# A change to a kernel

A Trainium2 kernel in Tile for eight cores. Each change is traced through the code before it is run; then its result is given, and at the end why.

## The inputs

From the reference program:

~~~python
D_MODEL = 1024
BATCH = 1
SEQ = 512
DEPTH = 1
CTX_LEN = 256
GRID_W = 64
GLA_HEADS = 4
GLA_DK = 128
GLA_DV = 256
GLA_RANK = 16
GLA_TAU = 16.0
GLA_CHUNK = 64
GLA_QK = GLA_HEADS * GLA_DK
GLA_V = GLA_HEADS * GLA_DV
RET_HEADS = 4
RET_DK = 128
RET_DV = 256
RET_CHUNK = 128
RET_QK = RET_HEADS * RET_DK
RET_V = RET_HEADS * RET_DV
ROPE_BASE = 10000.0
N_GROUPS = 4
EXPERTS_PER_GROUP = 8
N_EXPERTS = N_GROUPS * EXPERTS_PER_GROUP
TOP_K = 2
EXPERT_FF = 256
MOE_BLOCK = 128
NORM_EPS = 1e-6
IN_SPLITS = (GLA_QK, GLA_QK, GLA_V, GLA_V, GLA_RANK, GLA_RANK,
             RET_QK, RET_QK, RET_V, RET_V, D_MODEL, D_MODEL)
IN_WIDTH = sum(IN_SPLITS)
kernel_name = 'hybrid_gla_retention_hmoe_dit_block'
_drawn_inputs = setup_float32
def setup_float32(seed: int = 0) -> dict:
    key = jax.random.key(0)
    ks = jax.random.split(key, 24)
    def nrm(k, shape, scale):
        return jax.random.normal(k, shape, jnp.float32) * scale
    D = D_MODEL
    return {
        'x': nrm(ks[0], (BATCH, SEQ, D), 1.0),
        'c': nrm(ks[1], (BATCH, D), 1.0),
        'ctx': nrm(ks[2], (BATCH, CTX_LEN, D), 1.0),
        'c_ctx': nrm(ks[3], (D,), 1.0),
        'w_ada': nrm(ks[4], (DEPTH, D, 6 * D), D ** -0.5),
        'b_ada': nrm(ks[5], (DEPTH, 6 * D), 0.02),
        'norm_mix': 1.0 + nrm(ks[6], (DEPTH, D), 0.05),
        'norm_ffn': 1.0 + nrm(ks[7], (DEPTH, D), 0.05),
        'w_in': nrm(ks[8], (DEPTH, D, IN_WIDTH), D ** -0.5),
        'gla_lr_w': nrm(ks[9], (DEPTH, 2, GLA_RANK, GLA_QK), GLA_RANK ** -0.5),
        'gla_lr_b': nrm(ks[10], (DEPTH, 2, GLA_QK), 0.1),
        'gla_norm': 1.0 + nrm(ks[11], (DEPTH, GLA_DV), 0.05),
        'w_branch_gla': nrm(ks[12], (DEPTH, GLA_V, D), GLA_V ** -0.5),
        'w_branch_ret': nrm(ks[13], (DEPTH, RET_V, D), RET_V ** -0.5),
        'w_out': nrm(ks[14], (DEPTH, D, D), D ** -0.5),
        'w_router_group': nrm(ks[15], (DEPTH, D, N_GROUPS), D ** -0.5),
        'b_router_group': nrm(ks[16], (DEPTH, N_GROUPS), 0.01),
        'w_router_expert': nrm(ks[17], (DEPTH, D, N_EXPERTS), D ** -0.5),
        'b_router_expert': nrm(ks[18], (DEPTH, N_EXPERTS), 0.01),
        'w_expert_gate': nrm(ks[19], (DEPTH, N_EXPERTS, D, EXPERT_FF), D ** -0.5),
        'w_expert_up': nrm(ks[20], (DEPTH, N_EXPERTS, D, EXPERT_FF), D ** -0.5),
        'w_expert_down': nrm(ks[21], (DEPTH, N_EXPERTS, EXPERT_FF, D), EXPERT_FF ** -0.5),
        'norm_final': 1.0 + nrm(ks[22], (D,), 0.05),
    }
def setup_float32(seed=0):
    import zlib
    import numpy as np
    out = dict(_drawn_inputs(seed))
    spreads = {}
    factors = {'b_router_group': 5.789, 'b_router_expert': 2.854, 'gla_lr_b': 2.741}
    for name, (base, spread) in spreads.items():
        noise = np.random.default_rng([zlib.crc32(name.encode()), seed]).standard_normal(out[name].shape)
        drawn = base * np.exp(spread * noise) if base else spread * noise
        out[name] = __import__('jax').numpy.asarray(drawn.astype(out[name].dtype))
    for name, factor in factors.items():
        out[name] = (out[name] * factor).astype(out[name].dtype)
    return out
def setup_inputs():
    return {k: jnp.asarray(v).astype(jnp.bfloat16) for k, v in setup_float32(0).items()}
~~~

## The kernel

This version passes the check below. Parts that the changes do not touch are left out, as marked.

~~~python
import math
from contextlib import ExitStack
import ml_dtypes
import numpy as np
import concourse.bass as bass
from concourse import mybir
BF = mybir.dt.bfloat16
F32 = mybir.dt.float32
U16 = mybir.dt.uint16
F16 = mybir.dt.float16
ACT = mybir.ActivationFunctionType
ALU = mybir.AluOpType
AX = mybir.AxisListType
GROUPS = [list(range(8))]
EPS = 1e-6
def input_shard_spec():
    return {}
def _tables():
    p = np.arange(128)
    f = np.zeros((128, 320), np.float32)
    f[:, 0:128] = np.eye(128)
    same = (p[:, None] // 64 == p[None, :] // 64) & (p[:, None] % 32 == p[None, :] % 32)
    f[:, 128:256] = same / 1024.0
    f[:, 256:320] = (p[:, None] // 64 * 32 + p[:, None] % 32 == p[None, 0:64]) / 1024.0
    b = np.zeros((128, 1412), np.float32)
    b[:, 0:128] = np.eye(128)
    perm = np.zeros((128, 128))
    for m in range(128):
        if m % 64 < 32:
            perm[m + 32, m] = -1.0
        else:
            perm[m - 32, m] = 1.0
    b[:, 128:256] = perm
    b[:, 256:384] = p[:, None] < p[None, :]
    b[:, 384:512] = p[None, :] < p[:, None]
    for m in range(128):
        b[m // 32 % 2, 1156 + m] = 1.0
        b[2 + m // 32 % 2, 1284 + m] = 1.0
    b[0:32, 512:640] = p[0:32, None] == p[None, :] % 32
    for v in range(4):
        for m in range(128):
            o = 4 * v + 2 * (m // 32 % 2)
            b[o:o + 2, 640 + v * 128 + m] = 1.0
    for c in range(4):
        b[4 + 2 * c:6 + 2 * c, 1152 + c] = 1.0
    rope = np.zeros((2, 128, 2, 512), np.float32)
    rope[0, :, 0, :] = 1.0
    t = np.arange(512)
    inv = 10000.0 ** (-np.arange(32, dtype=np.float32) / 32)
    for m in range(128):
        pos = (t // 64) if m < 64 else (t % 64)
        ang = pos.astype(np.float32) * inv[m % 32]
        rope[1, m, 0, :] = np.cos(ang)
        rope[1, m, 1, :] = np.sin(ang)
    core = np.zeros((8, 128, 4), np.float32)
    for r in range(8):
        h = r % 4
        if r < 4:
            core[r, :, 0] = 1.0
        else:
            core[r, :, 1] = 1.0
            for d, base in enumerate((-5.0, -5.5)):
                lg = math.log1p(-(2.0 ** (base - h))) * 16.0
                core[r, :, 2 + d] = lg - math.log(-math.expm1(lg))
    io = np.zeros((128, 516), np.float16)
    io[:, 0:512] = np.arange(1, 513)
    io[:, 512:516] = 1 + 128 * np.arange(4)
    return f, b.astype(ml_dtypes.bfloat16), rope.astype(ml_dtypes.bfloat16), core, io
def kernel(tc, ins, outs):
    nc = tc.nc
    with ExitStack() as es:
        _body(tc, nc, ins, outs, es)
def _body(tc, nc, ins, outs, es):
    V, A, P, T, S = nc.vector, nc.scalar, nc.gpsimd, nc.tensor, nc.sync
    keep = es.enter_context(tc.sbuf_pool(name="keep", bufs=1))
    work = es.enter_context(tc.sbuf_pool(name="wk", bufs=2))
    psum = es.enter_context(tc.psum_pool(name="ps", bufs=1))
    cnt = [0]
    SHARE = {
        "x": "m8a", "wa2": "m8a", "weu1": "m8a",
        "hT": "m8b", "H2": "m8b", "R": "m8b", "wvg": "m8c", "wed0": "m8c",
        "oT0": "m8d", "xg": "m8d", "F": "m8d", "oT1": "m8e", "GG": "m8e",
        "wo0": "m8f", "Y": "m8f", "wo1": "m8g", "part": "m8g",
        "xc": "m4a", "sgate": "m4a", "wa1": "m4b", "wm": "m4b", "th": "m4c", "St": "m4c",
        "w_k": "m2a", "hl": "m2a", "w_q": "m2b", "h2": "m2b", "rope": "m2c", "hf": "m2c", "vl": "m2d", "h2T": "m2d", "dg4": "m2d",
        "AT": "m1a", "h2b": "m1a", "lrl": "m1f", "a2h": "m2a", "of": "m1b", "pkc": "m1b", "dg2": "m1b", "shb": "m2c", "lr512": "m1g", "osrc1": "m1g", "lr256": "m1h", "osrc2": "m1h", "oS1": "m1d", "nr4": "m1d", "dum": "m1c", "ysrc": "m1c",
    }
    WTAG = {"da": ("f512", 5), "dm": ("f512", 5), "xx": ("f512", 5), "r0": ("f512", 5), "ru": ("f512", 5), "a2": ("f512", 5),
            "nj": ("sqj", 2), "sqj": ("sqj", 2), "yg": ("f256", 3), "sil": ("f256", 3), "nb": ("f256", 3)}
    def sb(shape, dt=BF, name=None):
        cnt[0] += 1
        n = name or f"t{cnt[0]}"
        return keep.tile(shape, dt, name=n, tag=SHARE.get(n, n))
    kp = sb
    def wk(shape, dt=BF, tag="w"):
        cnt[0] += 1
        tg, bufs = WTAG.get(tag, (tag, 2))
        return work.tile(shape, dt, name=f"{tag}{cnt[0]}", tag=tg, bufs=bufs)
    def ps(shape, dt=F32, tag="ch"):
        cnt[0] += 1
        return psum.tile(shape, dt, name=f"ps{cnt[0]}", tag=tag, bufs={"ch": 4, "kq": 2, "pj": 2}[tag])
    SYNC = mybir.DependencyInfo(mybir.DependencyClass.Sync, mybir.DependencyReason.DATA)
    ORDER = mybir.DependencyInfo(mybir.DependencyClass.NoSync, mybir.DependencyReason.DATA)
    def after(inst, *deps, kind=SYNC):
        for d in deps:
            tc.add_manual_dep(inst.ins, d.ins.name, kind)
        return inst
    chain = []
    def load(out, in_, *deps, lag=4):
        d = S.dma_start(out=out, in_=in_)
        if len(chain) >= lag:
            after(d, chain[-lag])
        after(d, *deps)
        chain.append(d)
        if pend:
            after(S.dma_start(out=pend[0][0], in_=pend[0][1]), d, kind=ORDER)
            pend.pop(0)
        return d
    pend = []
    A.preload_act_table_set("natural_log_exp_and_others")
# ... lines 121 to 129 left out
    A.dma_start(out=ct[:, 0], in_=ins["c"][0].rearrange("(p k) -> p k", k=8))
    A.dma_start(out=ct[:, 1], in_=ins["c_ctx"][:].rearrange("(p k) -> p k", k=8))
    cb = kp([128, 1412], name="cb")
    A.dma_start(out=cb[:, 0:128], in_=d_b[:, 0:128])
    ident = cb[:, 0:128]
    dum = kp([128, 512], name="dum")
    P.memset(dum[:], 0.0)
    def warm(n, *deps):
        p = ps([128, 512], tag="pj")
        for _ in range(n):
            after(T.matmul(p[:], lhsT=dum[:, 0:128], rhs=dum[:], start=True, stop=True), *deps, kind=ORDER)
# ... lines 141 to 152 left out
    x = sb([128, 4, 1024], name="x")
    def xload(i, n=1):
        return S.dma_start(out=x[:, i:i + n], in_=ins["x"][0, i * 128:(i + n) * 128].rearrange("(t p) d -> p t d", p=128))
    xload(0)
# ... lines 157 to 164 left out
    P.memset(eps[:], EPS)
    def rsqrt_a(out, in_, n, scale=1.0):
        t = wk([128, n], F32, tag=f"rs{n}")
        A.activation(out=t[:], in_=in_, func=ACT.Ln, bias=eps[:], scale=scale)
        return A.activation(out=out, in_=t[:], func=ACT.Exp, scale=-0.5)
    def rsqrt(out, in_, n, scale=None):
        t = wk([128, n], F32, tag=f"rs{n}")
        if scale is None:
            V.tensor_scalar(out=t[:], in0=in_, scalar1=EPS, scalar2=None, op0=ALU.add)
        else:
            V.tensor_scalar(out=t[:], in0=in_, scalar1=scale, scalar2=EPS, op0=ALU.mult, op1=ALU.add)
        P.tensor_tensor(out=out, in0=t[:], in1=mhalf[:, 0:n], op=ALU.pow)
    def exchange(dst, src, pat, kind, sizes=None):
        with tc.collective(replica_groups=GROUPS, shared_outs=[dst], sems=1) as cc:
            (recv,) = cc.sems
            n = cc.remote_dma_broadcast_einops(dst, src, remote_sem=recv, **{kind: pat}, **({"sizes": sizes} if sizes else {}))
            cc.wait_inc(recv, n, acquire=[dst])
    ctf = ct[:].rearrange("p a b -> p (a b)")
    ec = sb([128, 16], F32, name="ec")
    A.activation(out=ec[:], in_=ctf, func=ACT.Exp, scale=-1.0)
    V.tensor_scalar(out=ec[:], in0=ec[:], scalar1=1.0, scalar2=None, op0=ALU.add)
    V.reciprocal(ec[:], ec[:])
    scf = sb([128, 2, 8], F32, name="scf")
    V.tensor_tensor(out=scf[:].rearrange("p a b -> p (a b)"), in0=ec[:], in1=ctf, op=ALU.mult)
    sct = sb([128, 4, 8], name="sct")
    V.tensor_copy(sct[:, 0:2], scf[:])
    V.tensor_tensor(out=sct[:, 2:4], in0=scf[:], in1=sct[:, 0:2], op=ALU.subtract)
# ... lines 192 to 200 left out
    V.tensor_tensor(out=a1[:], in0=pa[:, :, 0:2], in1=bt[:].unsqueeze(2).to_broadcast([128, 2, 2]), op=ALU.add)
# ... lines 202 to 211 left out
    ami = V.scalar_tensor_tensor(out=am[:], in0=g16[:, 8:16, :], scalar=1.0, in1=vt[:, 0:8].unsqueeze(2).to_broadcast([128, 8, 2]), op0=ALU.add, op1=ALU.mult)
    def small(out, in_, *deps):
        return after(S.dma_start(out=out, in_=in_), *(deps or (ami,)))
    chain.append(after(xload(2, 2), a1i))
    def wcols(off, n, dst):
        load(dst, w_in[:, bass.ds(off, n)].rearrange("(k p) c -> p k c", p=128), ami)
    wlr = sb([128, 8, 32], name="wlr")
# ... lines 219 to 234 left out
    def build_h(tiles, cc, hT, eng):
# ... lines 236 to 250 left out
        W = nt * 128
# ... lines 252 to 254 left out
                    ptp = ps([128, 2, W], tag=("kq", "pj", "ch", "ch")[k // 2])
                pt = ptp[:, k % 2]
            else:
                pt = ps([128, W], tag=("kq", "pj", "ch", "ch")[k % 4])[:]
# ... lines 259 to 270 left out
    for j in range(2):
        load(wa2[:, 4 * j:4 * j + 4], w_ada[:, bass.ds(2048 + pid * 512, 512)].rearrange("(p k) c -> p k c", k=8)[:, 4 * j:4 * j + 4])
    def late_small(out, in_):
        pend.append((out, in_))
    ba2 = sb([2, 512], name="ba2")
# ... lines 276 to 290 left out
    nr4 = kp([4, 512], name="nr4")
# ... lines 292 to 295 left out
    io = kp([128, 516], F16, name="io")
# ... lines 297 to 304 left out
    for j in range(4):
        load(wo[j // 2][:, 2 * (j % 2):2 * (j % 2) + 2, :], ins["w_out"][0, j * 256:j * 256 + 256].rearrange("(k p) c -> p k c", p=128))
    def expert_load(nm, dst, e):
        load(dst, ins[nm][0, bass.ds(pid + 8 * e, 1)].rearrange("o (k p) c -> p (o k) c", p=128))
    weg = sb([128, 4, 8, 256], name="weg")
    weu = [sb([128, 2, 8, 256], name="weu0"), None]
    wed = [None, sb([128, 2, 2, 1024], name="wed1")]
# ... lines 312 to 320 left out
    V.tensor_scalar(out=gwm[:], in0=pgw[:], scalar1=isg, scalar2=None, op0=ALU.mult)
    bz = sb([128, 2], F32, name="bz")
    V.scalar_tensor_tensor(out=bz[:], in0=vt[:, 8:10], scalar=isg, in1=core[:, 2:4], op0=ALU.mult, op1=ALU.add)
    gn = sb([128, 2], F32, name="gn")
    V.tensor_scalar(out=gn[:], in0=vt[:, 10:12], scalar1=isg, scalar2=isr, op0=ALU.mult, op1=ALU.add)
    def projT(w, h, W, m=128, dep=None, tag="pj"):
        p = ps([m, W], tag=tag)
        for k in range(8):
            mm = T.matmul(p[:], lhsT=w[:, k, :], rhs=h[:, k, :], start=k == 0, stop=k == 7)
            if dep is not None:
                after(mm, dep, kind=ORDER)
        return p
    Eall = [sb([128, 6, 2], F32), sb([128, 6, 2], F32)]
    last_exp = []
    def low_rank(h, W):
        plr = ps([128, W], tag="pj")
        for k in range(2):
            for g in range(4):
                T.matmul(plr[32 * g:32 * g + 32, :], lhsT=wlr[:, 2 * g + k, :], rhs=h[:, 2 * g + k, :], start=k == 0, stop=k == 1)
        lr = sb([128, W], name=f"lr{W}")
        A.copy(lr[:], plr[:])
        return lr
    def decays(lr, W, need_q, at, d):
        n = W // 128
        out = []
# ... lines 346 to 375 left out
    lrl = low_rank(hT, 512)
    lrc = low_rank(hTc, 256)
    dl, dc = [], []
    for d in range(2):
        dl.append(decays(lrl, 512, True, (2, 0), d))
        dc.append(decays(lrc, 256, False, (0, 4), d))
    def ktrans(kk, n, eng):
        p = ps([128, n, 128], BF)
        for i in range(n):
            T.transpose(p[:, i], kk[:, i * 128:i * 128 + 128], ident)
        t = sb([128, n, 128])
        if eng == 0:
            A.copy(t[:], p[:])
        else:
            V.tensor_copy(t[:], p[:])
        return t
    def rope_apply(w, scale):
        p = projT(w, hT, 512, tag="kq")
        t = wk([128, 512], BF, tag="rt")
        A.activation(out=t[:], in_=p[:], func=ACT.Copy)
        r0 = wk([128, 512], F32, tag="r0")
        V.scalar_tensor_tensor(out=r0[:], in0=p[:], scalar=scale, in1=rope[:, 0], op0=ALU.mult, op1=ALU.mult)
        pp = ps([128, 512])
        T.matmul(pp[:], lhsT=cb[:, 128:256], rhs=t[:], start=True, stop=True)
        u = wk([128, 512], F32, tag="ru")
        V.scalar_tensor_tensor(out=u[:], in0=pp[:], scalar=scale, in1=rope[:, 1], op0=ALU.mult, op1=ALU.mult)
        r = sb([128, 512], F32)
        P.tensor_tensor(out=r[:], in0=r0[:], in1=u[:], op=ALU.add)
        return r
    kr = rope_apply(wk_, 1.0)
    qr = rope_apply(wq, 128.0 ** -0.5)
    pa2 = ps([2, 512])
    for k in range(8):
        T.matmul(pa2[:], lhsT=sct[:, 0:3:2, k], rhs=wa2[:, k, :], start=k == 0, stop=False)
    T.matmul(pa2[:], lhsT=cb[0:2, 0:2], rhs=ba2[:], start=False, stop=True)
    a2h = wk([2, 1024], tag="sqj")
    A.copy(a2h[:, 0:512], pa2[:])
    V.tensor_tensor(out=a2h[:, 512:1024], in0=pa2[:], in1=a2h[:, 0:512], op=ALU.subtract)
    a2g = sb([16, 1024], name="a2g")
    exchange(a2g[:], a2h[:], "R p f -> S (R p) f", "repeat")
    weu[1] = sb([128, 2, 8, 256], name="weu1")
    for e in range(2):
        expert_load("w_expert_up", weu[1][:, e], e + 2)
    pk_ = projT(wk_, hTc, 256)
    pk = sb([128, 256], F32, name="pkc")
    A.copy(pk[:], pk_[:])
    kc = []
    for d in range(2):
        t = sb([128, 256])
        V.tensor_tensor(out=t[:], in0=pk[:], in1=dc[d]["ek"][:], op=ALU.mult)
        kc.append(t)
    vc = sb([128, 2, 256], name="vc")
    pvc = ps([128, 2, 256], tag="pj")
    for t in range(2):
        for k in range(8):
            T.matmul(pvc[:, t], lhsT=hTc[:, k, t * 128:t * 128 + 128], rhs=wvg[:, k, 0:256], start=k == 0, stop=k == 7)
    A.copy(vc[:], pvc[:])
    kcT = [ktrans(kc[d], 2, 0) for d in range(2)]
    kk, qq = [], []
    for d in range(2):
        t = sb([128, 512])
        V.tensor_tensor(out=t[:], in0=kr[:], in1=dl[d]["ek"][:], op=ALU.mult)
        kk.append(t)
    for d in range(2):
        t = sb([128, 512])
        P.tensor_tensor(out=t[:], in0=qr[:], in1=dl[d]["eq"][:], op=ALU.mult)
        qq.append(t)
    klT = [ktrans(kk[d], 4, 0) for d in range(2)]
    vl = sb([128, 4, 256], name="vl")
    sgate = sb([128, 4, 256], F32, name="sgate")
    for t in range(2):
        p = ps([128, 2, 256], tag="pj")
        for b in range(2):
            for k in range(8):
                T.matmul(p[:, b], lhsT=hT[:, k, (2 * t + b) * 128:(2 * t + b) * 128 + 128], rhs=wvg[:, k, 0:256], start=k == 0, stop=k == 7)
        A.copy(vl[:, 2 * t:2 * t + 2], p[:])
    Dst = []
    for d in range(2):
        dd = sb([128, 5], F32)
        ef = Eall[d][:].rearrange("p n c -> p (n c)")
        V.tensor_tensor(out=dd[:], in0=ef[:, 1:10:2], in1=ef[:, 2:12:2], op=ALU.mult)
        Dst.append(dd)
    Sin = [{}, {}]
    prev = [None, None]
    for n in range(5):
        for d in range(2):
            pos_ = n if d == 0 else 5 - n
            if d == 0:
                kT, vv, i = (kcT[0], vc, pos_) if pos_ < 2 else (klT[0], vl, pos_ - 2)
                dcol = n
            else:
                kT, vv, i = (kcT[1], vc, pos_ - 4) if pos_ >= 4 else (klT[1], vl, pos_)
                dcol = pos_ - 1
            p = ps([128, 256])
            T.matmul(p[:], lhsT=kT[:, i], rhs=vv[:, i], start=True, stop=prev[d] is None)
            if prev[d] is not None:
                T.matmul(p[:], lhsT=ident, rhs=prev[d][:], start=False, stop=True)
            s = sb([128, 256])
            if d == 0:
                A.activation(out=s[:], in_=p[:], func=ACT.Copy, scale=Dst[d][:, dcol:dcol + 1])
            else:
                V.tensor_scalar(out=s[:], in0=p[:], scalar1=Dst[d][:, dcol:dcol + 1], scalar2=None, op0=ALU.mult)
            prev[d] = s
            if n >= 1:
                Sin[d][n - 1 if d == 0 else 4 - n] = s
    pA = []
    for d in range(2):
        p = ps([128, 4, 128])
        for i in range(4):
            sl = slice(i * 128, i * 128 + 128)
            lastA = T.matmul(p[:, i], lhsT=kk[d][:, sl], rhs=qq[d][:, sl], start=True, stop=True)
        pA.append(p)
    AT = sb([128, 4, 128], name="AT")
    A.copy(AT[:], pA[0][:])
    V.copy_predicated(AT[:], cb[:, 384:512].bitcast(U16).unsqueeze(1).to_broadcast([128, 4, 128]), pA[1][:])
    last_gate = []
    pre18 = after(A.preload_act_table(ACT.Silu), *last_exp, kind=ORDER)
    for t in range(2):
        p = ps([128, 2, 256], tag="pj")
        for b in range(2):
            for k in range(8):
                T.matmul(p[:, b], lhsT=hT[:, k, (2 * t + b) * 128:(2 * t + b) * 128 + 128], rhs=wvg[:, k, 256:512], start=k == 0, stop=k == 7)
        last_gate.append(after(A.activation(out=sgate[:, 2 * t:2 * t + 2], in_=p[:], func=ACT.Silu), pre18, kind=ORDER))
    wed[0] = sb([128, 2, 2, 1024], name="wed0")
    for e in range(2):
        expert_load("w_expert_down", wed[0][:, e], e)
    oTt = [sb([128, 2, 8, 256], name=f"oT{i}") for i in range(2)]
    oT = [oTt[i // 2][:, i % 2] for i in range(4)]
    ysrc = kp([128, 512], name="ysrc")
    osrc = [None] * 4
    order = (1, 2, 0, 3)
# ... lines 507 to 514 left out
        T.matmul(p, lhsT=AT[:, i], rhs=vl[:, i], start=True, stop=False)
        T.matmul(p, lhsT=qq[0][:, sl], rhs=Sin[0][i][:], start=False, stop=False)
        last_po = T.matmul(p, lhsT=qq[1][:, sl], rhs=Sin[1][i][:], start=False, stop=True)
        bs = wk([128, 6], F32, tag="st")
        V.bn_stats(out=bs[:], in_=p)
        V.bn_aggr(out=mv[:, i], in_=bs[:])
    e2 = sb([128, 4], F32, name="e2")
    V.scalar_tensor_tensor(out=e2[:], in0=mv[:, :, 0], scalar=isg, in1=mv[:, :, 0], op0=ALU.mult, op1=ALU.mult)
    V.scalar_tensor_tensor(out=e2[:], in0=e2[:], scalar=EPS, in1=mv[:, :, 1], op0=ALU.add, op1=ALU.add)
    mu = sb([128, 4], F32, name="mu")
    V.tensor_scalar(out=mu[:], in0=mv[:, :, 0], scalar1=isr, scalar2=-1.0, op0=ALU.mult, op1=ALU.mult)
    rso = sb([128, 4], F32, name="rso")
    P.tensor_tensor(out=rso[:], in0=e2[:], in1=mhalf[:], op=ALU.pow)
    nmu = sb([128, 4], F32, name="nmu")
    V.tensor_tensor(out=nmu[:], in0=mu[:], in1=rso[:], op=ALU.mult)
# ... lines 530 to 535 left out
        on = wk([128, 256], BF, tag="on")
        V.tensor_tensor(out=on[:], in0=nb[:], in1=sgate[:, i], op=ALU.mult)
# ... lines 538 to 541 left out
        last_o.append(A.activation(out=o[:, 0], in_=pt[:, 0], func=ACT.Copy, scale=gn[:, 0:1]))
        V.tensor_scalar(out=o[:, 1], in0=pt[:, 1], scalar1=gn[:, 1:2], scalar2=None, op0=ALU.mult)
# ... lines 544 to 547 left out
        last_gate.append(after(A.activation(out=th[:, b], in_=p[:], func=ACT.Tanh, scale=0.5), pre18, kind=ORDER))
    pre6 = after(A.preload_act_table_set("natural_log_exp_and_others"), *last_gate, *last_o, kind=ORDER)
    with tc.collective(replica_groups=GROUPS, shared_outs=[oT[i] for i in range(4)], sems=4) as cc:
        sems = list(cc.sems)
        ns = []
        for n, i in enumerate(order):
            ns.append(cc.remote_dma_broadcast_einops(oT[i], osrc[i][:].rearrange("p b t -> p (b t)"), remote_sem=sems[n], repeat="R p f -> S p R f"))
        for n, i in enumerate(order):
            cc.wait_inc(sems[n], ns[n], acquire=[oT[i]])
    for i in order:
        p = ps([128, 2, 128])
        ov = oT[i].rearrange("p r (b t) -> p (r b) t", t=128)
        for br_i in range(2):
            for k in range(8):
                T.matmul(p[:, br_i], lhsT=wb[:, br_i * 8 + k, :], rhs=ov[:, br_i * 8 + k, :], start=k == 0, stop=k == 7)
        yg = wk([128, 2, 128], F32, tag="yg")
        V.scalar_tensor_tensor(out=yg[:], in0=th[:, :, i * 128:i * 128 + 128], scalar=1.0, in1=p[:], op0=ALU.add, op1=ALU.mult)
        V.tensor_tensor(out=ysrc[:, i * 128:i * 128 + 128], in0=yg[:, 0], in1=yg[:, 1], op=ALU.add)
    yT = kp([128, 8, 64], name="yT")
    exchange(yT[:], ysrc[:].rearrange("p (s t) -> p s t", t=64), "R p S f -> S p R f", "rearrange")
    nf2 = kp([128, 2, 512], name="nf2")
    for v in range(2):
        p = ps([128, 512])
        T.matmul(p[:], lhsT=cb[0:4, 1156 + v * 128:1284 + v * 128], rhs=nr4[:], start=True, stop=True)
        A.copy(nf2[:, v], p[:])
    bc = kp([128, 4, 512], F32, name="bc")
    for v in range(4):
        p = ps([128, 512])
        sel = cb[0:16, 640 + v * 128:768 + v * 128]
        T.matmul(p[:], lhsT=sel, rhs=a2g[:, 0:512], start=True, stop=False)
        T.matmul(p[:], lhsT=sel, rhs=a2g[:, 512:1024], start=False, stop=True)
        if v == 2:
            V.scalar_tensor_tensor(out=bc[:, v], in0=p[:], scalar=1.0, in1=nf2[:, 0], op0=ALU.add, op1=ALU.mult)
        else:
            A.activation(out=bc[:, v], in_=p[:], func=ACT.Copy, scale=0.5 if v == 0 else 1.0)
    wrf = kp([128, 8, 36], F32, name="wrf")
    V.tensor_copy(wrf[:], wr[:])
    brf = kp([1, 36], F32, name="brf")
    V.tensor_copy(brf[:], br[:])
    onef = kp([1, 64], F32, name="onef")
    P.memset(onef[:], 1.0)
    ones = kp([128, 128], name="ones")
    P.memset(ones[:], 1.0)
    pn = ps([128, 8], BF)
    T.transpose(pn[:], nfr[:], ident[0:8, 0:8])
    nfc = sb([128, 8], F32, name="nfc")
    V.tensor_copy(nfc[:], pn[:])
    pc = ps([128, 4, 4])
    for i in range(4):
        for v in range(2):
            T.matmul(pc[:, i], lhsT=a2g[:, v * 512 + i * 128:v * 512 + i * 128 + 128], rhs=cb[0:16, 1152:1156], start=v == 0, stop=v == 1)
    cc4 = sb([128, 2, 2, 4], F32, name="cc4")
    V.tensor_copy(cc4[:], pc[:].rearrange("p i (v h) -> p v h i", v=2))
    A2c = sb([128, 8], F32, name="A2c")
    V.scalar_tensor_tensor(out=A2c[:], in0=cc4[:, 1].rearrange("p h i -> p (h i)"), scalar=1.0, in1=nfc[:], op0=ALU.add, op1=ALU.mult)
    wrm = kp([128, 8, 36], F32, name="wrm")
    V.tensor_tensor(out=wrm[:], in0=wrf[:], in1=A2c[:].unsqueeze(2).to_broadcast([128, 8, 36]), op=ALU.mult)
    shb = sb([128, 8, 64], F32, name="shb")
    V.tensor_copy(shb[:], cc4[:, 0].rearrange("p h i -> p (h i)").unsqueeze(2).to_broadcast([128, 8, 64]))
    pcs = ps([64, 36])
    for k in range(8):
        T.matmul(pcs[:], lhsT=shb[:, k], rhs=wrf[:, k], start=k == 0, stop=False)
    T.matmul(pcs[:], lhsT=onef[:], rhs=brf[:], start=False, stop=True)
    cst = kp([64, 36], F32, name="cst")
    V.tensor_copy(cst[:], pcs[:])
    ph = ps([128, 512])
# ... lines 614 to 619 left out
    V.tensor_tensor(out=hl[:], in0=ph[:], in1=bc[:, 0], op=ALU.mult)
    V.tensor_tensor(out=hl[:], in0=hl[:], in1=xo[:], op=ALU.add)
    jk = wk([128, 512], BF, tag="nj")
    s1 = wk([128, 1], F32, tag="ns")
    A.activation(out=jk[:], in_=hl[:], func=ACT.Square, accum_out=s1[:])
    pf = ps([128, 2])
    T.matmul(pf[:, 0:1], lhsT=fold, rhs=s1[:], start=True, stop=True)
# ... lines 627 to 631 left out
    A.activation(out=rt_[:], in_=pf[0:64, 1:2], func=ACT.Ln, bias=eps[0:64])
    A.activation(out=r2t[:], in_=rt_[:], func=ACT.Exp, scale=-0.5)
    h2 = sb([128, 512], F32, name="h2")
    V.scalar_tensor_tensor(out=h2[:], in0=hl[:], scalar=r2[:], in1=bc[:, 2], op0=ALU.mult, op1=ALU.mult)
    h2b = sb([128, 512], name="h2b")
    V.tensor_tensor(out=h2b[:], in0=h2[:], in1=bc[:, 1], op=ALU.add)
    H2 = sb([128, 8, 512], name="H2")
# ... lines 639 to 650 left out
    lg = sb([64, 36], F32, name="lg")
    V.scalar_tensor_tensor(out=lg[:], in0=pl[:], scalar=r2t[:], in1=cst[:], op0=ALU.mult, op1=ALU.add)
    nm = sb([64, 8], F32, name="nm")
    V.tensor_reduce(out=nm[:, 0:1], in_=lg[:, 0:4], axis=AX.X, op=ALU.max)
    oh = sb([64, 4], F32, name="oh")
    V.tensor_scalar(out=oh[:], in0=lg[:, 0:4], scalar1=nm[:, 0:1], scalar2=None, op0=ALU.is_ge)
    gd = sb([64, 4], F32, name="gd")
    V.tensor_scalar(out=gd[:], in0=lg[:, 0:4], scalar1=nm[:, 0:1], scalar2=None, op0=ALU.subtract)
    eg = sb([64, 4], F32, name="eg")
    x1 = A.activation(out=eg[:], in_=gd[:], func=ACT.Exp, accum_out=nm[:, 2:3])
    se = sb([64, 4, 8], F32, name="se")
    V.tensor_tensor(out=se[:], in0=lg[:, 4:36].rearrange("p (g e) -> p g e", g=4), in1=oh[:].unsqueeze(2).to_broadcast([64, 4, 8]), op=ALU.mult)
    sel = sb([64, 8], F32, name="sel")
    V.tensor_reduce(out=sel[:], in_=se[:].rearrange("p g e -> p e g"), axis=AX.X, op=ALU.add)
    top = sb([64, 8], F32, name="top")
    V.max(out=top[:], in_=sel[:])
    ed = sb([64, 8], F32, name="ed")
    V.tensor_scalar(out=ed[:], in0=sel[:], scalar1=top[:, 0:1], scalar2=None, op0=ALU.subtract)
    ex = sb([64, 8], F32, name="ex")
    x2 = A.activation(out=ex[:], in_=ed[:], func=ACT.Exp)
    m2 = sb([64, 8], F32, name="m2")
    V.scalar_tensor_tensor(out=m2[:], in0=sel[:], scalar=top[:, 1:2], in1=ex[:], op0=ALU.is_ge, op1=ALU.mult, accum_out=nm[:, 4:5])
    V.tensor_tensor(out=nm[:, 5:6], in0=nm[:, 4:5], in1=nm[:, 2:3], op=ALU.mult)
    V.reciprocal(nm[:, 6:7], nm[:, 5:6])
    V.tensor_scalar(out=m2[:], in0=m2[:], scalar1=nm[:, 6:7], scalar2=None, op0=ALU.mult)
    wt = sb([64, 8, 4], name="wt")
    V.tensor_tensor(out=wt[:], in0=m2[:].unsqueeze(2).to_broadcast([64, 8, 4]), in1=oh[:].unsqueeze(1).to_broadcast([64, 8, 4]), op=ALU.mult)
    after(A.preload_act_table(ACT.Silu), x1, x2, kind=ORDER)
    WT = sb([128, 4, 4], name="WT")
    exchange(WT[:], wt[:], "R (j p) S e -> S (R p) j e", "rearrange", {"p": 16})
    M = sb([128, 4, 4], name="M")
    V.tensor_scalar(out=M[:], in0=WT[:], scalar1=0.0, scalar2=None, op0=ALU.is_gt)
    C = sb([128, 4, 4], name="C")
    P.memset(C[:, 0], 0.0)
    for j in range(3):
        V.tensor_tensor(out=C[:, j + 1], in0=C[:, j], in1=M[:, j], op=ALU.add)
    pp = ps([128, 16])
    T.matmul(pp[:], lhsT=cb[:, 256:384], rhs=M[:].rearrange("p j e -> p (j e)"), start=True, stop=False)
    T.matmul(pp[:], lhsT=ones[:], rhs=C[:].rearrange("p j e -> p (j e)"), start=False, stop=True)
    M1 = sb([128, 4, 4], F32, name="M1")
    V.tensor_tensor(out=M1[:], in0=pp[:].rearrange("p (j e) -> p j e", e=4), in1=io[:, 512:516].unsqueeze(1).to_broadcast([128, 4, 4]), op=ALU.add)
    V.tensor_tensor(out=M1[:], in0=M1[:], in1=M[:], op=ALU.mult)
    slot = sb([128, 4], F32, name="slot")
    V.tensor_reduce(out=slot[:], in_=M1[:], axis=AX.X, op=ALU.add)
    wtok = sb([128, 4], F32, name="wtok")
    GG = sb([128, 2, 4, 512], name="GG")
    G, Gw = GG[:, 0], GG[:, 1]
    for j in range(4):
        V.tensor_scalar(out=G[:, j], in0=io[:, 0:512], scalar1=slot[:, j:j + 1], scalar2=None, op0=ALU.is_equal)
    V.tensor_reduce(out=wtok[:], in_=WT[:], axis=AX.X, op=ALU.add)
    for j in range(4):
        V.tensor_scalar(out=Gw[:, j], in0=io[:, 0:512], scalar1=slot[:, j:j + 1], scalar2=wtok[:, j:j + 1], op0=ALU.is_equal, op1=ALU.mult)
    xg = sb([128, 8, 512], name="xg")
    pgu = [ps([128, 4, 128]) for _ in range(4)]
    def gu(k):
        for e in range(4):
            for w_i, w in enumerate((weg[:, e], weu[e // 2][:, e % 2])):
                for b in range(2):
                    T.matmul(pgu[e][:, w_i * 2 + b], lhsT=w[:, k, b * 128:b * 128 + 128], rhs=xg[:, k, e * 128:e * 128 + 128], start=k + w_i + b == 0, stop=k == 7 and w_i + b == 2)
    for i in range(8):
        p = ps([128, 512], tag=("pj", "kq")[i % 2])
        for j in range(4):
            T.matmul(p[:], lhsT=H2[:, j // 2 * 4 + i // 4 * 2 + j % 2, (i % 4) * 128:(i % 4) * 128 + 128], rhs=G[:, j], start=j == 0, stop=j == 3)
        if i % 2 == 0:
            V.tensor_copy(xg[:, i], p[:])
        else:
            A.copy(xg[:, i], p[:])
        if i > 0:
            gu(i - 1)
    gu(7)
    St = sb([128, 4, 512], name="St")
    hid = []
    for e in range(4):
        s = wk([128, 2, 128], F32, tag="sil")
        A.activation(out=s[:], in_=pgu[e][:, 0:2], func=ACT.Silu)
        t = sb([128, 2, 128])
        V.tensor_tensor(out=t[:], in0=s[:], in1=pgu[e][:, 2:4], op=ALU.mult)
        hid.append(t)
    for e in range(4):
        p = ps([128, 4, 128], BF)
        for j in range(4):
            T.transpose(p[:, j], Gw[:, j, e * 128:e * 128 + 128], ident)
        V.tensor_copy(St[:, e], p[:].rearrange("p a b -> p (a b)"))
    Y = sb([128, 4, 1024], name="Y")
    for e in range(4):
        for h in range(2):
            py = ps([128, 512], tag=("pj", "kq")[h])
            for b in range(2):
                T.matmul(py[:], lhsT=hid[e][:, b], rhs=wed[e // 2][:, e % 2, b, h * 512:h * 512 + 512], start=b == 0, stop=b == 1)
            if h == 0:
                A.copy(Y[:, e, 0:512], py[:])
            else:
                V.tensor_copy(Y[:, e, 512:1024], py[:])
    part = sb([128, 8, 512], name="part")
    R = sb([128, 8, 512], name="R")
    F = sb([128, 8, 512], name="F")
    hf = sb([128, 512], F32, name="hf")
    of = sb([128, 512], name="of")
    out_v = outs[0][0].rearrange("(r a l) (h f) -> a h l r f", a=2, l=32, h=2)
    for a in range(2):
        for j in range(2):
            for h in range(2):
                p = ps([128, 512], tag=("ch", "kq")[h])
                for e in range(4):
                    T.matmul(p[:], lhsT=St[:, e, (2 * a + j) * 128:(2 * a + j) * 128 + 128], rhs=Y[:, e, h * 512:h * 512 + 512], start=e == 0, stop=e == 3)
                if h == 0:
                    V.tensor_copy(part[:, 4 * a + 2 * h + j], p[:])
                else:
                    A.copy(part[:, 4 * a + 2 * h + j], p[:])
        exchange(R[64 * a:64 * a + 64], part[:, 4 * a:4 * a + 4], "R (S p) q f -> S (q p) R f", "rearrange", {"p": 16})
    for a in range(2):
        rows = slice(64 * a, 64 * a + 64)
        pr = ps([128, 512], tag="pj")
        for r in range(8):
            T.matmul(pr[rows, :], lhsT=ident[rows, rows], rhs=R[rows, r], start=r == 0, stop=r == 7)
        V.tensor_tensor(out=hf[rows, :], in0=pr[rows, :], in1=bc[rows, 3], op=ALU.mult)
        V.tensor_tensor(out=hf[rows, :], in0=hf[rows, :], in1=hl[rows, :], op=ALU.add)
        jk = wk([128, 512], BF, tag="nj")
        s1 = wk([128, 1], F32, tag="ns")
        A.activation(out=jk[rows, :], in_=hf[rows, :], func=ACT.Square, accum_out=s1[rows, :])
        pf = ps([128, 1], tag="pj")
        T.matmul(pf[rows, :], lhsT=fold[rows, rows], rhs=s1[rows, :], start=True, stop=True)
        t = wk([128, 1], F32, tag="fe")
        V.tensor_scalar(out=t[rows, :], in0=pf[rows, :], scalar1=EPS, scalar2=None, op0=ALU.add)
        r3 = wk([128, 1], F32, tag="r3")
        P.tensor_tensor(out=r3[rows, :], in0=t[rows, :], in1=mhalf[rows, 0:1], op=ALU.pow)
        V.scalar_tensor_tensor(out=of[rows, :], in0=hf[rows, :], scalar=r3[rows, :], in1=nf2[rows, 1], op0=ALU.mult, op1=ALU.mult)
        exchange(F[rows], of[rows, :], "R p f -> S p R f", "repeat")
        for h in range(2):
            S.dma_start(out=out_v[a, h], in_=F[64 * a + 32 * h:64 * a + 32 * h + 32])
~~~

## The check

Each version is built for the chip and then run in the instruction-level simulator with its race detector on. The run must end, and the outputs must be finite and agree with the reference within bounds. A version can fail by a data race, a semaphore race, a deadlock, NaN or inf, wrong values, a read of memory that it has not written, or a refusal by the build. The simulator fills memory that was never written with NaN and refuses most reads of bytes that still belong to an earlier tile. Tile gives a tile its slot at its first write; tiles of one tag take their slots in the order in which the code first writes them, while other ready work may be reordered; a deadlock over slots is found when the kernel is built.

## Change 1, to the kernel above

~~~diff
--- before.py
+++ after.py
@@ -7,12 +7,15 @@
 BF = mybir.dt.bfloat16
 F32 = mybir.dt.float32
 U16 = mybir.dt.uint16
+I32 = mybir.dt.int32
 F16 = mybir.dt.float16
 ACT = mybir.ActivationFunctionType
 ALU = mybir.AluOpType
 AX = mybir.AxisListType
 GROUPS = [list(range(8))]
 EPS = 1e-6
+WN = 128
+PK = 256
 def input_shard_spec():
     return {}
 def _tables():
@@ -64,7 +67,7 @@
                 core[r, :, 2 + d] = lg - math.log(-math.expm1(lg))
     io = np.zeros((128, 516), np.float16)
     io[:, 0:512] = np.arange(1, 513)
-    io[:, 512:516] = 1 + 128 * np.arange(4)
+    io[:, 512:516] = 1 + WN * np.arange(4)
     return f, b.astype(ml_dtypes.bfloat16), rope.astype(ml_dtypes.bfloat16), core, io
 def kernel(tc, ins, outs):
     nc = tc.nc
@@ -79,11 +82,11 @@
     SHARE = {
         "x": "m8a", "wa2": "m8a", "weu1": "m8a",
         "hT": "m8b", "H2": "m8b", "R": "m8b", "wvg": "m8c", "wed0": "m8c",
-        "oT0": "m8d", "xg": "m8d", "F": "m8d", "oT1": "m8e", "GG": "m8e",
+        "oT0": "m8d", "xg": "m8d", "F": "m8d", "oT1": "m8e", "Gw": "m8e", "H2T": "m8d",
         "wo0": "m8f", "Y": "m8f", "wo1": "m8g", "part": "m8g",
         "xc": "m4a", "sgate": "m4a", "wa1": "m4b", "wm": "m4b", "th": "m4c", "St": "m4c",
         "w_k": "m2a", "hl": "m2a", "w_q": "m2b", "h2": "m2b", "rope": "m2c", "hf": "m2c", "vl": "m2d", "h2T": "m2d", "dg4": "m2d",
-        "AT": "m1a", "h2b": "m1a", "lrl": "m1f", "a2h": "m2a", "of": "m1b", "pkc": "m1b", "dg2": "m1b", "shb": "m2c", "lr512": "m1g", "osrc1": "m1g", "lr256": "m1h", "osrc2": "m1h", "oS1": "m1d", "nr4": "m1d", "dum": "m1c", "ysrc": "m1c",
+        "AT": "m1a", "h2b": "m1a", "lrl": "m1f", "a2h": "m2a", "of": "m1b", "pkc": "m1b", "dg2": "m1b", "shb": "m2c", "G": "m2d", "hid0": "kc0", "hid1": "kc1", "hid2": "first0", "Y3": "m2a", "St3": "m1f", "G3": "m1a", "lr512": "m1g", "osrc1": "m1g", "lr256": "m1h", "osrc2": "m1h", "oS1": "m1d", "nr4": "m1d", "dum": "m1c", "ysrc": "m1c",
     }
     WTAG = {"da": ("f512", 5), "dm": ("f512", 5), "xx": ("f512", 5), "r0": ("f512", 5), "ru": ("f512", 5), "a2": ("f512", 5),
             "nj": ("sqj", 2), "sqj": ("sqj", 2), "yg": ("f256", 3), "sil": ("f256", 3), "nb": ("f256", 3)}
@@ -421,7 +424,7 @@
     A.copy(pk[:], pk_[:])
     kc = []
     for d in range(2):
-        t = sb([128, 256])
+        t = sb([128, 256], name=f"kc{d}")
         V.tensor_tensor(out=t[:], in0=pk[:], in1=dc[d]["ek"][:], op=ALU.mult)
         kc.append(t)
     vc = sb([128, 2, 256], name="vc")
@@ -470,7 +473,7 @@
             T.matmul(p[:], lhsT=kT[:, i], rhs=vv[:, i], start=True, stop=prev[d] is None)
             if prev[d] is not None:
                 T.matmul(p[:], lhsT=ident, rhs=prev[d][:], start=False, stop=True)
-            s = sb([128, 256])
+            s = sb([128, 256], name="first0" if n == 0 and d == 0 else None)
             if d == 0:
                 A.activation(out=s[:], in_=p[:], func=ACT.Copy, scale=Dst[d][:, dcol:dcol + 1])
             else:
@@ -586,6 +589,8 @@
     V.tensor_copy(brf[:], br[:])
     onef = kp([1, 64], F32, name="onef")
     P.memset(onef[:], 1.0)
+    z16 = kp([128, 16], name="z16")
+    P.memset(z16[:], 0.0)
     ones = kp([128, 128], name="ones")
     P.memset(ones[:], 1.0)
     pn = ps([128, 8], BF)
@@ -678,70 +683,153 @@
     after(A.preload_act_table(ACT.Silu), x1, x2, kind=ORDER)
     WT = sb([128, 4, 4], name="WT")
     exchange(WT[:], wt[:], "R (j p) S e -> S (R p) j e", "rearrange", {"p": 16})
-    M = sb([128, 4, 4], name="M")
-    V.tensor_scalar(out=M[:], in0=WT[:], scalar1=0.0, scalar2=None, op0=ALU.is_gt)
-    C = sb([128, 4, 4], name="C")
-    P.memset(C[:, 0], 0.0)
-    for j in range(3):
-        V.tensor_tensor(out=C[:, j + 1], in0=C[:, j], in1=M[:, j], op=ALU.add)
-    pp = ps([128, 16])
-    T.matmul(pp[:], lhsT=cb[:, 256:384], rhs=M[:].rearrange("p j e -> p (j e)"), start=True, stop=False)
-    T.matmul(pp[:], lhsT=ones[:], rhs=C[:].rearrange("p j e -> p (j e)"), start=False, stop=True)
-    M1 = sb([128, 4, 4], F32, name="M1")
-    V.tensor_tensor(out=M1[:], in0=pp[:].rearrange("p (j e) -> p j e", e=4), in1=io[:, 512:516].unsqueeze(1).to_broadcast([128, 4, 4]), op=ALU.add)
-    V.tensor_tensor(out=M1[:], in0=M1[:], in1=M[:], op=ALU.mult)
+    MT = sb([128, 4, 4], name="MT")
+    wej = WT[:].rearrange("p j e -> p e j")
+    V.tensor_scalar(out=MT[:], in0=wej, scalar1=0.0, scalar2=None, op0=ALU.is_gt)
+    C = sb([128, 17], name="C")
+    V.tensor_tensor_scan(out=C[:, 1:17], data0=MT[:].rearrange("p e j -> p (e j)"), data1=z16[:], initial=0.0, op0=ALU.add, op1=ALU.add)
+    pq = ps([128, 21])
+    T.matmul(pq[:, 0:16], lhsT=cb[:, 256:384], rhs=MT[:].rearrange("p e j -> p (e j)"), start=True, stop=False)
+    T.matmul(pq[:, 0:16], lhsT=ones[:], rhs=C[:, 0:16], start=False, stop=True)
+    T.matmul(pq[:, 16:21], lhsT=ones[:], rhs=C[:, 0:17:4], start=True, stop=True)
+    pos = pq[:, 0:16].rearrange("p (e j) -> p e j", j=4)
+    S1 = sb([128, 4, 4], F32, name="S1")
+    V.scalar_tensor_tensor(out=S1[:], in0=pos, scalar=1.0, in1=MT[:], op0=ALU.add, op1=ALU.mult)
     slot = sb([128, 4], F32, name="slot")
-    V.tensor_reduce(out=slot[:], in_=M1[:], axis=AX.X, op=ALU.add)
+    V.tensor_reduce(out=slot[:], in_=S1[:].rearrange("p e j -> p j e"), axis=AX.X, op=ALU.add)
+    G = sb([128, 4, PK], name="G")
+    for j in range(4):
+        V.tensor_scalar(out=G[:, j], in0=io[:, 0:PK], scalar1=slot[:, j:j + 1], scalar2=None, op0=ALU.is_equal)
+    offi = sb([1, 8], I32, name="offi")
+    V.tensor_scalar(out=offi[:, 0:5], in0=pq[0:1, 16:21], scalar1=float(PK), scalar2=None, op0=ALU.min)
+    reg = [0] + [T.value_load(offi[0:1, e:e + 1], min_val=0, max_val=PK) for e in range(1, 4)]
+    off = sb([128, 5], F32, name="off")
+    V.tensor_copy(off[:], pq[:, 16:21])
+    cnt_ = sb([128, 5], F32, name="cnt")
+    V.tensor_tensor(out=cnt_[:, 0:4], in0=off[:, 1:5], in1=off[:, 0:4], op=ALU.subtract)
+    ov = sb([1, 8], F32, name="ov")
+    V.tensor_scalar(out=ov[:, 0:4], in0=cnt_[0:1, 0:4], scalar1=float(WN), scalar2=None, op0=ALU.is_gt)
+    V.tensor_reduce(out=ov[:, 4:5], in_=ov[:, 0:4], axis=AX.X, op=ALU.max)
+    V.tensor_scalar(out=ov[:, 5:6], in0=off[0:1, 4:5], scalar1=float(PK), scalar2=2.0, op0=ALU.is_gt, op1=ALU.mult)
+    V.tensor_tensor(out=ov[:, 4:5], in0=ov[:, 4:5], in1=ov[:, 5:6], op=ALU.max)
+    ovi = sb([1, 8], I32, name="ovi")
+    V.tensor_copy(ovi[:, 0:5], ov[:, 0:5])
+    dpos = sb([128, 4, 4], F32, name="dpos")
+    V.tensor_tensor(out=dpos[:], in0=pos, in1=off[:, 0:4].unsqueeze(2).to_broadcast([128, 4, 4]), op=ALU.subtract)
+    cov = sb([128, 4, 4], F32, name="cov")
+    V.scalar_tensor_tensor(out=cov[:], in0=dpos[:], scalar=float(WN), in1=MT[:], op0=ALU.is_lt, op1=ALU.mult)
+    V.scalar_tensor_tensor(out=cov[:], in0=pos, scalar=float(PK), in1=cov[:], op0=ALU.is_lt, op1=ALU.mult)
+    S2 = sb([128, 4, 4], F32, name="S2")
+    V.tensor_tensor(out=S2[:], in0=dpos[:], in1=io[:, 512:516].unsqueeze(2).to_broadcast([128, 4, 4]), op=ALU.add)
+    V.tensor_tensor(out=S2[:], in0=S2[:], in1=cov[:], op=ALU.mult)
+    row = sb([128, 4], F32, name="row")
+    V.tensor_reduce(out=row[:], in_=S2[:].rearrange("p e j -> p j e"), axis=AX.X, op=ALU.add)
     wtok = sb([128, 4], F32, name="wtok")
-    GG = sb([128, 2, 4, 512], name="GG")
-    G, Gw = GG[:, 0], GG[:, 1]
+    V.tensor_reduce(out=wtok[:], in_=WT[:], axis=AX.X, op=ALU.add)
+    Gw = sb([128, 4, 4 * WN], name="Gw")
     for j in range(4):
-        V.tensor_scalar(out=G[:, j], in0=io[:, 0:512], scalar1=slot[:, j:j + 1], scalar2=None, op0=ALU.is_equal)
-    V.tensor_reduce(out=wtok[:], in_=WT[:], axis=AX.X, op=ALU.add)
-    for j in range(4):
-        V.tensor_scalar(out=Gw[:, j], in0=io[:, 0:512], scalar1=slot[:, j:j + 1], scalar2=wtok[:, j:j + 1], op0=ALU.is_equal, op1=ALU.mult)
-    xg = sb([128, 8, 512], name="xg")
-    pgu = [ps([128, 4, 128]) for _ in range(4)]
+        V.tensor_scalar(out=Gw[:, j], in0=io[:, 0:4 * WN], scalar1=row[:, j:j + 1], scalar2=wtok[:, j:j + 1], op0=ALU.is_equal, op1=ALU.mult)
+    xg = sb([128, 8, PK + WN], name="xg")
+    P.memset(xg[:, :, PK:], 0.0)
+    part = sb([128, 8, 512], name="part")
+    P.memset(part[:], 0.0)
+    pgu = [ps([128, 4, WN]) for _ in range(4)]
+    def gate_up(p, e, k, win):
+        for w_i, w in enumerate((weg[:, e], weu[e // 2][:, e % 2])):
+            for b in range(2):
+                T.matmul(p[:, w_i * 2 + b], lhsT=w[:, k, b * 128:b * 128 + 128], rhs=win, start=k + w_i + b == 0, stop=k == 7 and w_i + b == 2)
     def gu(k):
         for e in range(4):
-            for w_i, w in enumerate((weg[:, e], weu[e // 2][:, e % 2])):
-                for b in range(2):
-                    T.matmul(pgu[e][:, w_i * 2 + b], lhsT=w[:, k, b * 128:b * 128 + 128], rhs=xg[:, k, e * 128:e * 128 + 128], start=k + w_i + b == 0, stop=k == 7 and w_i + b == 2)
+            gate_up(pgu[e], e, k, xg[:, k, bass.ds(reg[e], WN)])
     for i in range(8):
-        p = ps([128, 512], tag=("pj", "kq")[i % 2])
+        p = ps([128, PK], tag=("pj", "kq")[i % 2])
         for j in range(4):
             T.matmul(p[:], lhsT=H2[:, j // 2 * 4 + i // 4 * 2 + j % 2, (i % 4) * 128:(i % 4) * 128 + 128], rhs=G[:, j], start=j == 0, stop=j == 3)
         if i % 2 == 0:
-            V.tensor_copy(xg[:, i], p[:])
+            V.tensor_copy(xg[:, i, 0:PK], p[:])
         else:
-            A.copy(xg[:, i], p[:])
+            A.copy(xg[:, i, 0:PK], p[:])
         if i > 0:
             gu(i - 1)
     gu(7)
     St = sb([128, 4, 512], name="St")
-    hid = []
-    for e in range(4):
-        s = wk([128, 2, 128], F32, tag="sil")
-        A.activation(out=s[:], in_=pgu[e][:, 0:2], func=ACT.Silu)
-        t = sb([128, 2, 128])
-        V.tensor_tensor(out=t[:], in0=s[:], in1=pgu[e][:, 2:4], op=ALU.mult)
-        hid.append(t)
-    for e in range(4):
+    cnt_h = [3, 2, 1, 0]
+    def hidden(p, width, rare=False):
+        s = wk([128, 2, width], F32, tag="sil")
+        A.activation(out=s[:], in_=p[:, 0:2], func=ACT.Silu)
+        t = wk([128, 2, width], BF, tag="on") if rare else sb([128, 2, width], name=f"hid{cnt_h.pop()}")
+        V.tensor_tensor(out=t[:], in0=s[:], in1=p[:, 2:4], op=ALU.mult)
+        return t
+    def down(out, h, e, mm=WN):
+        for c in range(2):
+            py = ps([128, 512], tag=("pj", "kq")[c])
+            for b in range(2):
+                T.matmul(py[0:mm], lhsT=h[:, b], rhs=wed[e // 2][:, e % 2, b, c * 512:c * 512 + 512], start=b == 0, stop=b == 1)
+            if c == 0:
+                A.copy(out[0:mm, 0:512], py[0:mm])
+            else:
+                V.tensor_copy(out[0:mm, 512:1024], py[0:mm])
+    def weights_by_slot(out, w):
         p = ps([128, 4, 128], BF)
         for j in range(4):
-            T.transpose(p[:, j], Gw[:, j, e * 128:e * 128 + 128], ident)
-        V.tensor_copy(St[:, e], p[:].rearrange("p a b -> p (a b)"))
+            T.transpose(p[0:WN, j], w[:, j], ident)
+        V.tensor_copy(out, p[0:WN].rearrange("p a b -> p (a b)"))
+    hid = [hidden(pgu[e], WN) for e in range(4)]
+    for e in range(4):
+        weights_by_slot(St[0:WN, e], Gw[:, :, e * WN:e * WN + WN])
     Y = sb([128, 4, 1024], name="Y")
     for e in range(4):
-        for h in range(2):
-            py = ps([128, 512], tag=("pj", "kq")[h])
-            for b in range(2):
-                T.matmul(py[:], lhsT=hid[e][:, b], rhs=wed[e // 2][:, e % 2, b, h * 512:h * 512 + 512], start=b == 0, stop=b == 1)
-            if h == 0:
-                A.copy(Y[:, e, 0:512], py[:])
-            else:
-                V.tensor_copy(Y[:, e, 512:1024], py[:])
-    part = sb([128, 8, 512], name="part")
+        down(Y[:, e], hid[e], e)
+    ENG = [mybir.EngineType.PE, mybir.EngineType.Activation, mybir.EngineType.DVE, mybir.EngineType.Pool, mybir.EngineType.SP]
+    over = nc.values_load(ovi[0:1, 4:5], min_val=0, max_val=2)
+    with tc.If(over == 1):
+        S3 = sb([128, 4, 4], F32, name="S3")
+        V.tensor_tensor(out=S3[:], in0=MT[:], in1=cov[:], op=ALU.subtract)
+        V.scalar_tensor_tensor(out=S3[:], in0=dpos[:], scalar=float(1 - WN), in1=S3[:], op0=ALU.add, op1=ALU.mult)
+        G3 = sb([128, 4, WN], name="G3")
+        St3 = sb([128, 512], name="St3")
+        Y3 = sb([128, 1024], name="Y3")
+        for e in range(4):
+            long = nc.values_load(ovi[0:1, e:e + 1], min_val=0, max_val=1)
+            with tc.If(long != 0):
+                start = T.value_load(offi[0:1, e:e + 1], min_val=0, max_val=PK - WN)
+                p3 = ps([128, 4, WN])
+                for k in range(8):
+                    gate_up(p3, e, k, xg[:, k, bass.ds(start + WN, WN)])
+                h3 = hidden(p3, WN, True)
+                for j in range(4):
+                    V.tensor_scalar(out=G3[:, j], in0=io[:, 0:WN], scalar1=S3[:, e, j:j + 1], scalar2=wtok[:, j:j + 1], op0=ALU.is_equal, op1=ALU.mult)
+                weights_by_slot(St3[0:WN], G3)
+                down(Y3, h3, e)
+                for a in range(2):
+                    for j in range(2):
+                        for h in range(2):
+                            p = ps([128, 512], tag=("ch", "kq")[h])
+                            t = 2 * a + j
+                            T.matmul(p[:], lhsT=St3[0:WN, t * 128:t * 128 + 128], rhs=Y3[0:WN, h * 512:h * 512 + 512], start=True, stop=True)
+                            V.tensor_tensor(out=part[:, 4 * a + 2 * h + j], in0=p[:], in1=part[:, 4 * a + 2 * h + j], op=ALU.add)
+    with tc.If(over == 2):
+        wd = sb([128, 4, 4], F32, name="wd")
+        V.tensor_tensor(out=wd[:], in0=MT[:], in1=cov[:], op=ALU.subtract)
+        V.tensor_tensor(out=wd[:], in0=wd[:], in1=wej, op=ALU.mult)
+        H2T = sb([128, 8, 512], name="H2T")
+        for i in range(8):
+            p = ps([128, 4, 128], BF)
+            for j in range(4):
+                T.transpose(p[:, j], H2[:, j // 2 * 4 + i // 4 * 2 + j % 2, (i % 4) * 128:(i % 4) * 128 + 128], ident)
+            V.tensor_copy(H2T[:, i], p[:].rearrange("p a b -> p (a b)"))
+        for e in range(4):
+            for t in range(4):
+                p3 = ps([128, 4, 128])
+                for k in range(8):
+                    gate_up(p3, e, k, H2T[:, k, t * 128:t * 128 + 128])
+                h3 = hidden(p3, 128, True)
+                for h in range(2):
+                    p = ps([128, 512], tag=("pj", "kq")[h])
+                    for b in range(2):
+                        T.matmul(p[:], lhsT=h3[:, b], rhs=wed[e // 2][:, e % 2, b, h * 512:h * 512 + 512], start=b == 0, stop=b == 1)
+                    q = t // 2 * 4 + 2 * h + t % 2
+                    V.scalar_tensor_tensor(out=part[:, q], in0=p[:], scalar=wd[:, e, t:t + 1], in1=part[:, q], op0=ALU.mult, op1=ALU.add)
     R = sb([128, 8, 512], name="R")
     F = sb([128, 8, 512], name="F")
     hf = sb([128, 512], F32, name="hf")
@@ -752,11 +840,9 @@
             for h in range(2):
                 p = ps([128, 512], tag=("ch", "kq")[h])
                 for e in range(4):
-                    T.matmul(p[:], lhsT=St[:, e, (2 * a + j) * 128:(2 * a + j) * 128 + 128], rhs=Y[:, e, h * 512:h * 512 + 512], start=e == 0, stop=e == 3)
-                if h == 0:
-                    V.tensor_copy(part[:, 4 * a + 2 * h + j], p[:])
-                else:
-                    A.copy(part[:, 4 * a + 2 * h + j], p[:])
+                    T.matmul(p[:], lhsT=St[0:WN, e, (2 * a + j) * 128:(2 * a + j) * 128 + 128], rhs=Y[0:WN, e, h * 512:h * 512 + 512], start=e == 0, stop=e == 3)
+                q = 4 * a + 2 * h + j
+                V.tensor_tensor(out=part[:, q], in0=p[:], in1=part[:, q], op=ALU.add)
         exchange(R[64 * a:64 * a + 64], part[:, 4 * a:4 * a + 4], "R (S p) q f -> S (q p) R f", "rearrange", {"p": 16})
     for a in range(2):
         rows = slice(64 * a, 64 * a + 64)
~~~

### Trace

**Step 1. Hunks in order.**
- Constants `I32`, `WN = 128`, `PK = 256`. The io columns become `1 + WN * arange(4)`, the same values.
- SHARE: `GG` goes. `Gw` joins m8e, `H2T` m8d, `G` m2d, `hid0..2` kc0/kc1/first0, `Y3` m2a, `St3` m1f, `G3` m1a.
- `kc{d}` and `first0` get names, and so tags.
- `z16` is added and zeroed by Pool.
- Routing block: `M`, old `C` and `M1` go. `MT`, a 17-column `C` filled by a scan, `pq`, `S1`, `offi`, registers, `off`, `ov`, `dpos`, `cov`, `S2`, `row` come in.
- Gathering shrinks to 256 packed columns, with register-offset windows in `xg` [128, 8, 384].
- `part` is zeroed earlier. Two `tc.If` blocks add rare work to it.
- The final combine adds into `part` on VectorE.

**Step 2. Windows.** `reg[e]` is at most PK = 256, and 256 + WN = 384 is the width of `xg`. Columns 256..383 come from `P.memset(xg[:, :, PK:], 0.0)` and 0..255 from the copies. In `over == 1`, `off[4]` is at most 256 and some count exceeds 128, so a long expert starts at or below 127. Then `start + WN` is at most 256 and the window ends by 384. In bounds.

**Step 3. PSUM.** `pq` is 21 fp32 columns, in one bank. The `start=True` on columns 16:21 clears the written bits of the bank, but the group on 0:16 has already ended with its second matmul, and the Trainium skill's PSUM page says that only bits, not data, are cleared. Columns 0:16 survive. The tag "ch" has four slots: `pq` and then four `pgu`. The last `pgu` waits for `pq`'s readers (`S1`, `offi`, `off`, `dpos`, `cov`), none of which needs `pgu`. No cycle there.

**Step 4. Gate/up and hidden.** `gate_up` starts once per bank, at k = 0, w_i = 0, b = 0. The other three column ranges find clear bits and overwrite, and later k values add. This matches the rule of one first matmul per bank. `cnt_h.pop()` gives 0, 1, 2, 3. Each `hid` is 512 bytes, as are `kc0`, `kc1` and `first0`, whose readers were the early transposes and the n = 1 state matmul. The slots are free.

**Step 5. Who writes each column of `C`?** The lines are `C = sb([128, 17], name="C")` and `V.tensor_tensor_scan(out=C[:, 1:17], ...)`. The scan fills columns 1..16. The matmuls read `C[:, 0:16]` and `C[:, 0:17:4]`, that is columns 0, 4, 8, 12, 16. Column 0 is in both reads. The removed block had `P.memset(C[:, 0], 0.0)`; the new one zeroes `z16` but nothing of `C`. "C" is not in SHARE, so the tag is its own, with no earlier tile. Column 0 is never written. On any run that gets this far, the first such matmul reads unwritten bytes, filled with NaN. This is a definite fault at run time.

**Step 6. m2a, asked as a slot question.** SHARE has `"w_k": "m2a"`, `"hl": "m2a"` and now `"Y3": "m2a"`, in `keep` with `bufs=1`. The `a2h` entry is idle, since `a2h` comes from `wk`. `Y3` is [128, 1024] bf16 = 2048 bytes; `hl` is [128, 512] fp32 = 2048 bytes by its use. The line that makes `hl` is left out (614 to 619). Its printed uses and its SHARE entry fit the pattern of `h2` and `hf`, which are made with `name=` equal to the variable.

When does `hl` end? It is written before routing and read again at the very end: `V.tensor_tensor(out=hf[rows, :], in0=hf[rows, :], in1=hl[rows, :], op=ALU.add)`, for a = 0 and a = 1. Its release depends on both reads.

When does `Y3` start? Its first write is in `down(Y3, h3, e)`, inside `tc.If(over == 1)`, which the code places before that read. The instructions exist in the build whichever way the branch goes.

**Step 7. Does the cycle close?**
- `Y3`'s first write needs the slot, so it needs `hl` released.
- `hl`'s last read needs `hf`, which needs `pr`, which needs `R`, written by the exchange of `part`.
- `part` is accumulated in the same `If`, with `St3` and `Y3` as operands, and in the combine that follows it.
- So `hl`'s last read comes after the `If`, and the `If` comes after `hl`'s release.

Reordering cannot help: the block is scheduled as a unit, and the dependence through `part` is real data. The wait closes on itself while the kernel is built, before any matmul runs.

**Step 8. The other shared tags.** `G3` follows `h2b` in m1a, and `h2b` feeds the exchange into `H2`, already finished. `St3` has m1f alone, since low_rank names its tile `lr512` or `lr256`. `G` follows `h2T` in m2d, used for the router logits. `H2T` in m8d follows `xg`, whose last readers are the `gate_up` calls of the first `If`, and precedes `F`. `H2` stays in m8b until `R`, written after the second `If`. `Gw` at 4 KiB fits m8e behind `oT1`. `part` follows `wo1` in m8g, earlier than before but after the out projection. None of these closes a loop.

**Step 9. Operands.** `scalar_tensor_tensor` takes `pos` from PSUM with an SBUF second input, so there is one PSUM tensor per instruction. Pool writes only SBUF. The scan writes counts up to 16 in bf16, which are exact. Whether the builder objects to a bf16 scan output, the Trainium skill does not say. In the combine, `in1=part` is in SBUF and `in0` in PSUM, which is legal.

**Step 10. Weighing.** Two faults stand. The unwritten column 0 of `C` is met only when the simulator runs. The m2a cycle between `hl` and `Y3` is met earlier, at the build, provided that the unseen line names `hl` as its SHARE entry suggests. The forecast is a deadlock over slots; if `hl` in fact lives elsewhere, the read of unwritten `C[:, 0]` would be the failure instead.

Verdict before the run: it deadlocks (chance of passing: 3 in 100).

### Result

The version deadlocked.

~~~text
concourse.bass_interp.DeadlockException: Deadlock detected!
Tile R_2736 (needed by I-2764, InstRemoteDMABroadcastHostgenTriggerAnt from kernel.py::181) is waiting for a slot of tag 'm8b' of pool 'keep' (bufs=1); all of that tag's slots are held by H2_1143.
Tile Y3_1550 (needed by I-1544, BassTileConditionalBlock from kernel.py::785) is waiting for a slot of tag 'm2a' of pool 'keep' (bufs=1); all of that tag's slots are held by hl_1122.
If the tiles on a line above must be live at the same time, raise bufs= for their tag or give some of them another tag.
Core 0, ins I-1963, BassTileConditionalBlock from kernel.py::811 deadlocked waiting for instruction I-1844, InstTensorTensor from kernel.py::810 to complete in instruction I-1963
Core 0, ins I-1963, BassTileConditionalBlock from kernel.py::811 deadlocked waiting for instruction I-1756, InstTensorTensor from kernel.py::810 to complete in instruction I-1963
~~~

## Trying a fix

Steps 6 and 7 found this fault: Y3_1550 waits in the conditional block I-1544 for m2a, held by hl_1122. The R_2736 line, m8b behind H2_1143, follows from that stall. Y3 needs another tag. Step 5's unwritten column 0 of C is mended too.

~~~diff
--- before.py
+++ after.py
@@ -87,5 +87,5 @@
         "xc": "m4a", "sgate": "m4a", "wa1": "m4b", "wm": "m4b", "th": "m4c", "St": "m4c",
         "w_k": "m2a", "hl": "m2a", "w_q": "m2b", "h2": "m2b", "rope": "m2c", "hf": "m2c", "vl": "m2d", "h2T": "m2d", "dg4": "m2d",
-        "AT": "m1a", "h2b": "m1a", "lrl": "m1f", "a2h": "m2a", "of": "m1b", "pkc": "m1b", "dg2": "m1b", "shb": "m2c", "G": "m2d", "hid0": "kc0", "hid1": "kc1", "hid2": "first0", "Y3": "m2a", "St3": "m1f", "G3": "m1a", "lr512": "m1g", "osrc1": "m1g", "lr256": "m1h", "osrc2": "m1h", "oS1": "m1d", "nr4": "m1d", "dum": "m1c", "ysrc": "m1c",
+        "AT": "m1a", "h2b": "m1a", "lrl": "m1f", "a2h": "m2a", "of": "m1b", "pkc": "m1b", "dg2": "m1b", "shb": "m2c", "G": "m2d", "hid0": "kc0", "hid1": "kc1", "hid2": "first0", "Y3": "m2b", "St3": "m1f", "G3": "m1a", "lr512": "m1g", "osrc1": "m1g", "lr256": "m1h", "osrc2": "m1h", "oS1": "m1d", "nr4": "m1d", "dum": "m1c", "ysrc": "m1c",
     }
     WTAG = {"da": ("f512", 5), "dm": ("f512", 5), "xx": ("f512", 5), "r0": ("f512", 5), "ru": ("f512", 5), "a2": ("f512", 5),
@@ -688,4 +688,5 @@
     V.tensor_scalar(out=MT[:], in0=wej, scalar1=0.0, scalar2=None, op0=ALU.is_gt)
     C = sb([128, 17], name="C")
+    P.memset(C[:, 0:1], 0.0)
     V.tensor_tensor_scan(out=C[:, 1:17], data0=MT[:].rearrange("p e j -> p (e j)"), data1=z16[:], initial=0.0, op0=ALU.add, op1=ALU.add)
     pq = ps([128, 21])
~~~

Tag m2b is last held by h2, 2048 bytes like Y3. Its printed reader is h2b, and its left-out readers likely end with the router logits, before the If; no later tile takes m2b. No space is added. The memset supplies the column that both matmuls read. The remaining risk is a fault inside the two conditional blocks or register windows that the deadlock hid; a pass is more likely than not. Chance of passing: 75 in 100.

The patched version passed the check.

The pass confirms that the patched version builds and agrees with the reference; it was not run on a chip. The patch cures the fault and gives up no part of the change. By the printed lines the tag m2c would serve too, since `shb` ends before the block and `hf` is written after it. Neither hunk was tested alone, so the memset's need rests on the code. The forecast guessed at left-out readers of `h2`.

## Why change 1 failed

A slot is freed only when every access to its holder is done, and a conditional block is scheduled as one unit, so it needs the slots of its tiles even if its branch would not be taken. Both rules are Tile's. Before the change no later tile followed `hl` in its tag, so its late reads held nothing up.

For column 0 of `C` the rule is the check's own: a version can fail by a read of memory that it has not written. The removed `P.memset(C[:, 0], 0.0)` had zeroed the start of the old `C`, and nothing took its place for the new one.

On a chip. The build stops while the instructions are being ordered, so no program exists and nothing reaches a chip.

The trace in hindsight. Steps 6 and 7 decided the case, and they hold. Step 8 rightly put the write of `R` after the second block, which is how the message's m8b line arises.

Step 6 rested on a left-out line for the name and tag of `hl`; the message settles it. Step 8 leaned on left-out lines for the uses of `h2b`, `h2T` and `wo1`, and the pass shows no cycle there.

Step 9 left open whether the builder accepts a bf16 scan output; the pass of the patched version settles that it does.

Step 5 named a second fault, column 0 of `C` unwritten. The build stopped before it could show. The printed code supports it, and the patched version writes that column.

To carry over. When a change gives a new tile the tag of an existing one with a single slot, find the existing tile's last read in the code. If the existing tile is first written before the new one, and that read depends on what the new tile helps to compute, or on anything else in the new tile's conditional block, the build deadlocks, even when the new tile sits in a conditional block that may never be taken.
